# A change to a kernel

A Trainium2 kernel in raw Bass. Each change is traced through the code before it is run; then its result is given, and at the end why.

## The inputs

From the reference program:

~~~python
D_MODEL = 1024
BATCH = 1
SEQ = 1024
DEPTH = 1
DEC_BATCH = 8
DEC_SEQ = 1
PAST_LEN = 8192
PAGE_SIZE = 128
D_ATTN = D_MODEL // 2
D_CONV = D_MODEL // 2
N_HEADS = 8
HEAD_DIM = D_ATTN // N_HEADS
N_KV_HEADS = N_HEADS
N_IDX_HEADS = 8
IDX_DIM = 64
TOPK_MAX = 256
CONV_W = 31
N_BUCKETS = 32
MAX_DISTANCE = 128
Q_BLOCK = 128
EPS = 1e-6
D_IN_PROJ = 2 * D_ATTN + 2 * N_KV_HEADS * HEAD_DIM + N_IDX_HEADS * IDX_DIM + IDX_DIM + N_IDX_HEADS + 3 * D_CONV
kernel_name = "hymba_dsa_conformer_decode_step"
_drawn_inputs = setup_inputs
def setup_inputs(seed: int = 0) -> dict:
    key = jax.random.key(seed)
    ks = jax.random.split(key, 20)
    n_pages = PAST_LEN // PAGE_SIZE
    n_phys = (DEC_BATCH * n_pages * 5) // 4
    nrm = jax.random.normal
    f32 = jnp.float32
    x_prompt = nrm(ks[0], (BATCH, SEQ, D_MODEL), f32)
    x_sample = nrm(ks[1], (DEC_BATCH, DEC_SEQ, D_MODEL), f32)
    cache_k = nrm(ks[2], (DEPTH, n_phys, PAGE_SIZE, N_KV_HEADS, HEAD_DIM), f32)
    cache_v = nrm(ks[3], (DEPTH, n_phys, PAGE_SIZE, N_KV_HEADS, HEAD_DIM), f32)
    cache_k_idx = nrm(ks[4], (DEPTH, n_phys, PAGE_SIZE, IDX_DIM), f32)
    state_conv = 0.5 * nrm(ks[5], (DEPTH, DEC_BATCH, CONV_W - 1, D_CONV), f32)
    page_table = jax.random.permutation(ks[6], n_phys)[:DEC_BATCH * n_pages].reshape(DEC_BATCH, n_pages).astype(jnp.int32)
    rel_bias = 0.5 * nrm(ks[7], (N_BUCKETS, N_HEADS), f32)
    norm_g = 1.0 + 0.05 * nrm(ks[8], (DEPTH, D_MODEL), f32)
    w_in = nrm(ks[9], (DEPTH, D_MODEL, D_IN_PROJ), f32) * (D_MODEL ** -0.5)
    q_norm_g = 1.0 + 0.05 * nrm(ks[10], (DEPTH, HEAD_DIM), f32)
    k_norm_g = 1.0 + 0.05 * nrm(ks[11], (DEPTH, HEAD_DIM), f32)
    dw_w = nrm(ks[12], (DEPTH, CONV_W, D_CONV), f32) * (CONV_W ** -0.5)
    dw_b = 0.02 * nrm(ks[13], (DEPTH, D_CONV), f32)
    ln_g = 1.0 + 0.05 * nrm(ks[14], (DEPTH, D_CONV), f32)
    ln_b = 0.02 * nrm(ks[15], (DEPTH, D_CONV), f32)
    w_out = nrm(ks[16], (DEPTH, D_ATTN + D_CONV, D_MODEL), f32) * ((D_ATTN + D_CONV) ** -0.5)
    return {'x_prompt': x_prompt, 'x_sample': x_sample, 'cache_k': cache_k, 'cache_v': cache_v,
            'cache_k_idx': cache_k_idx, 'state_conv': state_conv, 'page_table': page_table,
            'rel_bias': rel_bias, 'norm_g': norm_g, 'w_in': w_in, 'q_norm_g': q_norm_g,
            'k_norm_g': k_norm_g, 'dw_w': dw_w, 'dw_b': dw_b, 'ln_g': ln_g, 'ln_b': ln_b,
            'w_out': w_out}
def setup_inputs(seed=0):
    import zlib
    import numpy as np
    out = dict(_drawn_inputs(seed))
    spreads = {}
    factors = {'rel_bias': 3.054, 'q_norm_g': 8.0, 'dw_b': 5.588, 'ln_g': 3.714, 'ln_b': 8.0}
    for name, (base, spread) in spreads.items():
        noise = np.random.default_rng([zlib.crc32(name.encode()), seed]).standard_normal(out[name].shape)
        drawn = base * np.exp(spread * noise) if base else spread * noise
        out[name] = jnp.asarray(drawn.astype(out[name].dtype))
    for name, factor in factors.items():
        out[name] = (out[name] * factor).astype(out[name].dtype)
    return out
~~~

## The kernel

This version passes the check below. Parts that the changes do not touch are left out, as marked.

~~~python
import concourse.bass as bass
from concourse import mybir
F32 = mybir.dt.float32
BF16 = mybir.dt.bfloat16
U16 = mybir.dt.uint16
U32 = mybir.dt.uint32
I32 = mybir.dt.int32
ALU = mybir.AluOpType
ACT = mybir.ActivationFunctionType
AXX = mybir.AxisListType.X
P = 128
D = 1024
KC = D // P
SEQ = 1024
NT = SEQ // P
NB = 8
ROWS = SEQ + NB
H = 8
# ... lines 19 to 91 left out
class PsumPlan:
# ... lines 93 to 99 left out
        before = [(self.ds[u], self.n[u]) for u in self.units if self.n[u] and self.units[u] & self.units[unit]]
# ... lines 101 to 103 left out
    def full(self, tag):
        u, n = self.at[tag]
        return self.fs[u], n
    def drained(self, tag):
        u, n = self.at[tag]
        return self.ds[u], n
    def fill_sem(self, tag):
        return self.fs[self.at[tag][0]]
    def drain_sem(self, tag):
        return self.ds[self.at[tag][0]]
def build(nc, offs, x_prompt, x_sample, cache_k, cache_v, cache_ki, state_conv, page_table, rel_bias, norm_g,
# ... lines 115 to 129 left out
    def sb(name, shape, dt, off=None):
        return nc.alloc_sbuf_tensor_at(name, shape, dt, offset=region(nbytes(shape, dt)) if off is None else off)
    rXT = region(KC * ROWS * 4)
    rW = region(2 * KC * 512 * 4)
    rQK = region(2 * 4 * SEQ * 4)
    rV = region(NT * 512 * 4)
    rQI = region(4 * SEQ * 4)
    rGC = region(4 * SEQ * 4)
    rU = region(4 * (CW - 1 + SEQ) * 4)
    rSC = region(4480 * 4)
    rKI = region(SEQ * 4)
    rTP = region(H * BAND * 4)
    rKV = region(8256)
    xT = sb("xT", [P, KC, ROWS], F32, rXT)
    W = sb("W", [P, 2, KC, 512], F32, rW)
    xn = sb("xn", [P, NT, D], F32, rQK)
    cin = sb("cin", [P, 4, 1024], F32, rQK)
    ct = sb("ct", [P, 4, 1024], F32, rQK + 16384)
# ... lines 148 to 154 stand in the diff
    glua_r = sb("glua_r", [P, 2, 512], F32, rV + 12288)
    gaT = sb("gaT", [P, 4, SEQ], F32, rQI)
    gB = sb("gB", [P, D], F32, rGC)
    kiN = sb("kiN", [P, NT, 2, HD], F32, rGC + 4096)
    drelu = sb("drelu", [P, 2, 512], F32, rGC + 8192)
    Qb = sb("Qb", [P, 4, 2, 4, 8], F32, rGC + 12288)
    Wb = sb("Wb", [P, 4, 4, 4], F32, rGC + 13312)
    wrep = sb("wrep", [NB, 16, 8], F32, rGC + 13568)
    rows34 = sb("rows34", [CW + 3, 512], F32, rGC + 14080)
    kiS = sb("kiS", [NB, HD], F32, rGC + 16128)
    ctmp = sb("ctmp", [P, 2, SEQ], F32, rGC)
    gcT = sb("gcT", [P, 4, SEQ], F32, rGC)
    zsr = sb("zsr", [NB, 4, 512], F32, rGC)
    mk = sb("mk", [P, 2, 512], F32, rGC + 8192)
    stN = sb("stN", [120, 2, 512], F32, rGC + 8192)
# ... lines 170 to 174 left out
    uT = sb("uT", [P, 4, CW - 1 + SEQ], F32, rU)
    conv = uT[:, :, CW - 1:CW - 1 + SEQ]
    oneh = sb("oneh", [NBK, FW], F32, rSC)
    selnew = sb("selnew", [NB, P], F32, rSC + 1536)
    SC = sb("SC", [P, 4480], F32, rSC)
    kiT = sb("kiT", [P, SEQ], F32, rKI)
# ... lines 181 to 186 left out
    eqm = sb("eqm", [P, SEQ], BF16, rKV)
    junk = sb("junk", [P, SEQ], BF16, rKV + 4096)
    srow = sb("srow", [NB, 512], F32, rKV + 6176)
    KVr = sb("KVr", [P, 3, 512], F32, rKV)
    dE = sb("dE", [P, SEG + 1], F32, rQK)
    dC = sb("dC", [P, SEG + 1], F32, rQK + 2080)
    dM = sb("dM", [P, SEG + 1], F32, rQK + 4160)
    OH = sb("OH", [P, 2, TOPK], F32, rQK + 6240)
    OA = sb("OA", [P, TOPK], F32, rQK + 8288)
    iota = sb("iota", [P, TOPK], F32, rQK + 9312)
    rbB = sb("rbB", [P, NBK, H], F32, rQK + 10336)
    ge = sb("ge", [P, 16, NBK + 1], F32, rQK)
    ohb = sb("ohb", [P, 16, NBK], F32, rQK + 2144)
    pv3 = sb("pv3", [P, 16, NBK], F32, rQK + 11360)
    Pm = sb("Pm", [P, 3, 1024], F32, rXT)
    PTs = sb("PTs", [P, 4, 1024], F32, rXT + 12288)
    prod = sb("prod", [P, 512], F32, rXT + 28672)
    stP = sb("stP", [P, 240], F32, rXT + 30720)
    Pn = sb("Pn", [P, 2, NB, 32], F32, rXT + 28672)
    LG = sb("LG", [P, 2, NB, H], F32, rXT + 31680)
    kat = [rKI]
    def sk(name, shape, dt):
        o = kat[0]
        kat[0] += (nbytes(shape, dt) + 31) // 32 * 32
        assert kat[0] <= rKI + SEQ * 4
        return sb(name, shape, dt, o)
    rQZ = region(4 * P * 4)
# ... lines 214 to 220 stand in the diff
    NC = offs["selnew"][0]
    Cc = sb("Cc", [P, NC], F32)
    def const(k, rows=P):
        a, n = offs[k]
        return Cc[0:rows, a:a + n]
    ident = const("ident")
    rb = sb("rb", [NBK, H], F32)
    rb0 = sb("rb0", [NB, H], F32)
    gqB = sb("gqB", [P, 2, HD], F32)
    ss = sb("ss", [P, 16], F32)
    rst = sb("rst", [P, 16], F32)
    rtm = sb("rtm", [P, 16], F32)
    nss = sb("nss", [P, 8], F32)
    nrs = sb("nrs", [P, 8], F32)
    ntm = sb("ntm", [P, 8], F32)
# ... lines 236 to 256 left out
    c32 = sb("c32", [P, 4, 32], F32, rQK + 16384)
# ... lines 258 to 270 left out
    sums = sk("sums", [P, NT * H], F32)
    mn = sk("mn", [P, 4], F32)
    rs8 = sk("rs8", [P, 8], F32)
# ... lines 274 to 276 left out
    def sc(i):
        a = sum((j + 1) * P for j in range(2, i))
# ... lines 279 to 283 left out
    plan = PsumPlan(nc, units)
    bank = {u: min(b) for u, b in units.items()}
    def pt(tag):
        return ps[:, bank[plan.at[tag][0]], :]
# ... lines 288 to 338 left out
    vv_in = [sem(f"vv_in{i}") for i in range(4)]
    st_in = sem("st_in")
    made = {n: sem(n) for n in (
        "equals_counted", "chosen_counted", "rank_selectors", "cache_rows", "own_key_flags", "key_bias", "decode_u", "decode_conv", "own_logit",
        "logits", "logit_max", "logits_exp", "probs", "probs_cleared", "own_value", "row_masked", "row_scales", "keys_used")}
    kv_in = [sem(f"kv_in{i}") for i in range(3)]
    v_used = sem("v_used")
    exp_done = sem("exp_done")
    pv_done = sem("pv_done")
    at_ready = sem("at_ready")
    row_sums = sem("row_sums")
    lnc = sem("ln_centered")
    lnq = sem("ln_squared")
    lnn = sem("ln_normed")
    lna = sem("ln_act")
# ... lines 354 to 360 stand in the diff
    QI_PIECES = [2, 5, 8, 11, 0, 1, 3, 4, 6, 7, 9, 10]
    def piece_rows(m):
# ... lines 363 to 369 stand in the diff
    ACT_BLOCKS = (7, 6, 4, 2)
    DVE_BLOCKS = (5, 3)
# ... lines 372 to 382 stand in the diff
        return min(len(DURING_SEARCH), (r + 1) * 33 // 32)
    def zn_stored(n):
        return 16 * sum(1 for j in range(n % 2, n + 1, 2) if NORMED[j][0] == "k")
    block = nc.Block()
    block.__enter__()
    @block.tensor
    def _(pe):
        seen = {}
        def wait(s, v):
            if seen.get(s.name, 0) < v:
                seen[s.name] = v
                pe.wait_ge(s, v)
        def begin(tag, unit):
            for s, v in plan.take(tag, unit):
                wait(s, v)
            return pt(tag)
        def mm(out, lhsT, rhs, start=True, stop=True):
            return nc.tensor.matmul(out, lhsT, rhs, start=start, stop=stop)
        def tr(out, in_, n=P):
            return nc.tensor.transpose(out, in_, ident[0:n, 0:n])
        wait(const_in, 16)
        for t in range(NT):
            wait(x_normed, t + 1)
            for half in range(2):
                o = begin(("xt", t, half), f"b{(2 * t + half) % 4}")
                for k in range(4):
                    last = tr(o[:, k * P:(k + 1) * P], xn[:, t, (4 * half + k) * P:(4 * half + k + 1) * P])
                last.then_inc(plan.fill_sem(("xt", t, half)), 1)
        wait(x_normed, NT + 1)
        o = begin(("xt", NT, 0), "b4")
        for k in range(KC):
            last = tr(o[:, k * NB:(k + 1) * NB], xs[:, k * P:(k + 1) * P], NB)
        last.then_inc(plan.fill_sem(("xt", NT, 0)), 1)
        wait(chan_in, 16 * 4)
        o = begin("chw", "b5")
        for c in range(4):
            last = tr(o[:, c * (CW + 3):(c + 1) * (CW + 3)], rows34[:, c * P:(c + 1) * P], CW + 3)
        last.then_inc(plan.fill_sem("chw"), 1)
        ring = [0]
        def natural(g, t):
# ... lines 423 to 428 left out
            o = begin(("z", g, t), f"b{ring[0] % 4}")
# ... lines 430 to 432 left out
            last.then_inc(plan.fill_sem(("z", g, t)), 1)
        def transposed(g, m):
# ... lines 435 to 437 left out
            o = begin(("zt", g, m), f"b{ring[0] % 4}")
# ... lines 439 to 441 left out
            last.then_inc(plan.fill_sem(("zt", g, m)), 1)
        def back_to_rows(g):
            for m in range(2, PIECES, 3):
                wait(*plan.drained(("zt", g, m)))
            o = begin(("z", g, NT), f"b{ring[0] % 4}")
            ring[0] += 1
            for c in range(4):
                last = tr(o[0:NB, c * P:(c + 1) * P], sx[:, c, :])
            last.then_inc(plan.fill_sem(("z", g, NT)), 1)
        def ki_transpose(t):
            wait(*plan.drained(("z", "kw", t)))
            o = begin(("kt", t), f"b{4 + t % 2}")
            tr(o[:, 0:P], kiN[:, t, :, :].rearrange("p a d -> p (a d)")).then_inc(plan.fill_sem(("kt", t)), 1)
# ... lines 455 to 460 left out
        o = begin("tp", "b4")
        mm(o[0:H, 0:FW], rb[0:NBK, 0:H], oneh[:, :]).then_inc(plan.fill_sem("tp"), 1)
        def last_rows(c):
            wait(u_done, 3 * c + 3)
            o = begin("cp", "b6") if c == 0 else pt("cp")
            last = tr(o[0:CW - 1, c * P:(c + 1) * P], uT[:, c, SEQ:SEQ + CW - 1])
            last.then_inc(plan.fill_sem("cp") if c == 3 else last_rows_read, 1)
# ... lines 468 to 473 left out
        def index_operands():
            wait(srow_done, 1)
            o = begin("Qb", "b4")
# ... lines 477 to 482 left out
            last.then_inc(plan.fill_sem("Qb"), 1)
            wait(wb_ready, 1)
            o = begin("Wb", "b5")
            mm(o[:, 0:16], wrep[:].rearrange("b a h -> b (a h)"), const("selpb", NB)).then_inc(plan.fill_sem("Wb"), 1)
        def own_score():
            wait(snew_ready, 1)
            o = begin("sn", "b6")
            mm(o[:, 0:1], selnew[:, :], sn[:, 8:9]).then_inc(plan.fill_sem("sn"), 1)
        for j, m in enumerate(QI_PIECES):
# ... lines 492 to 496 left out
            if j == 5:
                wait(made["decode_u"], 1)
                o = begin("urow", "b7")
                for c in range(4):
                    last = tr(o[0:NB, c * P:(c + 1) * P], sT[:, 1, c, :])
                last.then_inc(plan.fill_sem("urow"), 1)
# ... lines 503 to 506 left out
        def weigh(n):
            wait(drelu_done, n + 1)
            wait(*plan.drained("Wb"))
            o = begin(("dw", n), "b7")
            mm(o[0:16, :], Wb[:, n // 2].rearrange("p a b -> p (a b)"), drelu[:, n % 2, :]).then_inc(plan.fill_sem(("dw", n)), 1)
        def cached(n):
            wait(qb_ready, 1)
            o = begin(("ds", n), f"b{4 + n % 2}")
# ... lines 515 to 522 left out
            nc.tensor.matmul(ps[0:1, 6, 0:1], ident[0:1, 0:1], ident[0:1, 0:1], start=True, stop=True) \
                .then_inc(plan.fill_sem(("ds", n)), 1)
# ... lines 525 to 529 left out
        for n, (i, h) in enumerate(INDEX_STEPS):
            wait(qz_ready, n + 1)
            begin(("ix", i, h), ("SA", "SB")[n % 2])
# ... lines 533 to 537 left out
            last.then_inc(plan.fill_sem(("ix", i, h)), 1)
# ... lines 539 to 547 left out
        def equal_before():
            wait(made["equals_counted"], 1)
            o = begin("eqoff", "b6")
            mm(o[:, 0:1], const("strict"), dC[:, SEG:SEG + 1]).then_inc(plan.fill_sem("eqoff"), 1)
        def chosen_before():
            wait(made["chosen_counted"], 1)
            o = begin("off", "b7")
            mm(o[:, 0:1], const("strict"), dC[:, SEG:SEG + 1]).then_inc(plan.fill_sem("off"), 1)
        def rank_row(s):
            wait(made["rank_selectors"], 1)
            b, tl = RANKED[s]
            r = 32 * (b // 2)
            o = begin(("gr", s), f"b{6 + s % 2}")
            mm(o[:, :], OH[r:r + 32, b % 2, tl * P:(tl + 1) * P], dM[r:r + 32, 0:SEG]).then_inc(plan.fill_sem(("gr", s)), 1)
        def rank_pages(q):
            o = begin(("pages", q), f"b{6 + q % 2}")
            for s in range(4 * q, 4 * q + 4):
                b, tl = s // 2, s % 2
                r = 32 * (b // 2)
                last = mm(o[:, (s - 4 * q) * 5:(s - 4 * q) * 5 + 5], OH[r:r + 32, b % 2, tl * P:(tl + 1) * P], PTf[r:r + 32, :])
            last.then_inc(plan.fill_sem(("pages", q)), 1)
        def norm_transpose(n):
            g, t = NORMED[n]
# ... lines 571 to 573 left out
            o = begin(("tr", g, t), f"b{4 + n % 2}")
            for c in range(4):
                last = tr(o[:, c * P:(c + 1) * P], zN[:, n % 2, c * P:(c + 1) * P])
            last.then_inc(plan.fill_sem(("tr", g, t)), 1)
        def mean_of(tag, c_ap, n, unit, stat):
            o = begin((stat, tag), unit)
            for c in range(4):
                last = mm(o[:, 0:n], const("mean"), c_ap[:, c], c == 0, c == 3)
            last.then_inc(plan.fill_sem((stat, tag)), 1)
        def sl(half):
            return slice(half * 512, (half + 1) * 512)
        def row_variances(half):
            wait(lnq, half + 1)
            o = begin(("vc", half), f"b{6 + half}")
            for j in range(4):
                for c in range(4):
                    last = mm(o[:, j:j + 1], lnsq[:, c, j * P:(j + 1) * P], const("mean")[:, 0:1], c == 0, c == 3)
            last.then_inc(plan.fill_sem(("vc", half)), 1)
        def spread_rows(half):
            wait(made["row_scales"], 1)
            o = begin(("rs", half), f"b{6 + half}")
# ... lines 595 to 597 left out
            last.then_inc(plan.fill_sem(("rs", half)), 1)
        for n, (g, t) in enumerate(NORMED):
# ... lines 600 to 610 left out
                rank_pages(2 * (n - 9))
                rank_pages(2 * (n - 9) + 1)
            if n == 11:
                wait(taps_done, NTAP)
                mean_of(0, conv[:, :, sl(0)], 512, "b6", "mn")
                mean_of(1, conv[:, :, sl(1)], 512, "b7", "mn")
            if n in (13, 15):
                row_variances((n - 13) // 2)
            if n == 17:
                spread_rows(0)
                spread_rows(1)
        for n in range(len(NORMED) - 3, len(NORMED)):
            norm_transpose(n)
        tcount = [0]
        def t_unit():
            tcount[0] += 1
# ... lines 627 to 633 stand in the diff
            for e in range(2):
                begin(("S", 2 * p + e), units_[e])
            o = [pair_of(("S", 2 * p + e), L) for e in range(2)]
            for a in range(0, L, 512):
                b = min(a + 512, L)
                for e in range(2):
                    r = slice(64 * e, 64 * e + 64)
                    last = mm(o[e][:, a:b], qT[r, h // 2, i * P:(i + 1) * P], kT[r, h // 2, a:b])
                    if b == L:
                        last.then_inc(plan.fill_sem(("S", 2 * p + e)), 1)
        def probs_transpose(n, grp):
            i, h = STEPS[n]
            wait(exp_done, n + 1)
            o = begin(("pt", n, grp), t_unit())
            for kb in range(grp, min(grp + 4, i + 1)):
                last = tr(o[:, (kb - grp) * P:(kb - grp + 1) * P], Pm[:, n % 3, kb * P:(kb + 1) * P])
            last.then_inc(plan.fill_sem(("pt", n, grp)), 1)
        def values(p):
            i, h = STEPS[2 * p]
            if h == 0:
                begin(("o", i), "b6")
            o = pt(("o", i))[:, h // 2 * P:(h // 2 + 1) * P]
            for kb in range(i + 1):
                for e in range(2):
                    n = 2 * p + e
                    if kb % 4 == 0:
                        wait(*plan.drained(("pt", n, kb)))
                    last = mm(o[64 * e:64 * e + 64, :], V[:, kb, (h + e) * HD:(h + e + 1) * HD], PTs[:, n % 4, kb * P:(kb + 1) * P],
                              kb == 0, kb == i)
            if h == H - 2:
# ... lines 664 to 676 stand in the diff
            for c in range(4):
# ... lines 678 to 717 stand in the diff
                q = V_AT.index(n)
                half, tl = q // 2, q % 2
                if tl == 0:
                    wait(*plan.drained("pT"))
                    begin(("pv", half), "b7")
                o = pt(("pv", half))
                for g in range(4):
                    wait(vv_in[g], 16 * (q + 1))
# ... lines 726 to 732 stand in the diff
                for c in range(4):
                    for half in range(2):
                        last = mm(o[:, c * NB + 4 * half:c * NB + 4 * half + 4], zsr[:, 2, c * P:(c + 1) * P],
                                  ident[0:NB, 4 * half:4 * half + 4], True, False)
                        last = mm(o[:, c * NB + 4 * half:c * NB + 4 * half + 4], mk[:, half, c * P:(c + 1) * P],
                                  const("quad"), False, True)
                last.then_inc(plan.fill_sem("mixa"), 1)
        wo = W[:].rearrange("p a k n -> p (a k n)").rearrange("p (k n) -> p k n", n=D)
        def project(u, k, unit):
            t, half = Y[u]
            rows = P if t < NT else NB
# ... lines 744 to 750 stand in the diff
            elif k < 4:
                m = qT[:, k, t * P:(t + 1) * P]
            else:
                m = conv[:, k - 4, t * P:(t + 1) * P]
            last = mm(pt(("y", u))[0:rows, :], m, wo[:, k, sl(half)], k == 0, k == KC - 1)
            if k == KC - 1:
                last.then_inc(plan.fill_sem(("y", u)), 1)
        PAIRS = len(STEPS) // 2
        for p in range(PAIRS + 2):
            if p < PAIRS:
                scores(p)
            if 1 <= p <= PAIRS:
                for n in (2 * p - 2, 2 * p - 1):
                    for grp in range(0, STEPS[n][0] + 1, 4):
                        probs_transpose(n, grp)
            if p >= 2:
                values(p - 2)
            for n in (2 * p, 2 * p + 1):
                decode_piece(n)
                for q in range(Y_RATE * (n - Y_FROM), Y_RATE * (n - Y_FROM + 1)):
                    if 0 <= q < KC * YEARLY:
                        project(q // KC, q % KC, f"b{1 + 2 * (q // KC % 2)}")
            if p % 4 == 1 and p > 4:
                spread_sums(p // 4 - 1)
        for u in range(YEARLY, len(Y)):
# ... lines 776 to 778 left out
    def _(act):
# ... lines 780 to 797 left out
        copy(xT[:, :, SEQ:ROWS], pt(("xt", NT, 0))[:, 0:KC * NB].rearrange("p (k n) -> p k n", k=KC), ("xt", NT, 0))
# ... lines 799 to 919 left out
        def norm_out(n):
            g, t = NORMED[n]
            if t < NT:
# ... lines 923 to 928 left out
                copy(dst[:, :, t * P:(t + 1) * P], pt(("tr", g, t)).rearrange("p (c n) -> p c n", c=4), ("tr", g, t),
# ... lines 930 to 942 left out
        for n, (g, t) in enumerate(NORMED):
# ... lines 944 to 952 left out
            if n == 10:
                squares(0, half_of(0), lnsq)
            if n == 13:
                act.wait_ge(*plan.full(("vc", 0)))
                squares(1, half_of(1), lnsq)
        for n in range(len(NORMED) - 3, len(NORMED)):
            norm_out(n)
        def exps(n):
            i, h = STEPS[n]
            L = (i + 1) * P
            act.wait_ge(*plan.drained(("S", n)))
            nc.scalar.activation(Pm[:, n % 3, 0:L], Pm[:, n % 3, 0:L], ACT.Exp, bias=mn[:, n % 4:n % 4 + 1], scale=-1.0,
                                 accum_out=sums[:, n:n + 1]).then_inc(exp_done, 1)
        def probs_out(n):
            i, h = STEPS[n]
            for grp in range(0, i + 1, 4):
                w = min(4, i + 1 - grp) * P
# ... lines 970 to 991 stand in the diff
            if n >= 2:
                probs_out(n - 2)
            if n < len(STEPS):
                exps(n)
            if 2 <= n < 4:
                silus(n - 2, half_of(n - 2))
            decode_piece(n)
    @block.vector
    def _(v):
        steps = [0]
        vec = nc.vector
        def link(ins):
            steps[0] += 1
            ins.then_inc(chain_s, 1)
            v.wait_ge(chain_s, steps[0])
# ... lines 1007 to 1043 left out
        def taps(lo, hi):
            for m in range(lo, hi):
# ... lines 1046 to 1052 left out
                src = uT[:, c, j:j + SEQ]
# ... lines 1054 to 1197 left out
        def positions(s):
            b, tl = RANKED[s]
# ... lines 1200 to 1202 left out
            vec.tensor_scalar(pv3[:].rearrange("p a b -> p (a b)"), pt(("gr", s)), const("rank")[:, tl:tl + 1], 0.0, ALU.is_le, ALU.add,
                              accum_out=pos[:, tl * 8 + b:tl * 8 + b + 1]).then_inc(plan.drain_sem(("gr", s)), 1)
# ... lines 1205 to 1238 left out
        def norm(n):
            g, t = NORMED[n]
# ... lines 1241 to 1248 left out
            if n >= 2:
                g2, t2 = NORMED[n - 2]
                if t2 < NT:
                    v.wait_ge(*plan.full(("tr", g2, t2)))
# ... lines 1253 to 1278 left out
        for n in range(len(NORMED)):
# ... lines 1280 to 1299 left out
                center(1, 1, half_of(conv, 1), 512)
            if n == 14:
                for half in range(2):
                    tag = ("vc", half)
                    v.wait_ge(*plan.full(tag))
                    vec.tensor_scalar(ss[:, 4 * half:4 * half + 4], pt(tag)[:, 0:4], EPS, None, ALU.add).then_inc(plan.drain_sem(tag), 1)
                    v.wait_ge(*plan.drained(tag))
                rsqrt(rst[:, 0:8], ss[:, 0:8], rtm[:, 0:8])
                vec.memset(dsc[:, 4:5], 0.0).then_inc(made["row_scales"], 1)
        def decode_piece(n):
            if n == 11:
                v.wait_ge(zs_in, 16 * 2)
                v.wait_ge(zn_ready, len(NORMED))
                link(vec.memset(s64[:], 0.0))
                link(vec.tensor_tensor(zsr[:, 3, :], zq[:, :], zsr[:, 1, :], ALU.mult))
# ... lines 1315 to 1324 stand in the diff
                    link(vec.reduce_sum(cS[:, c, :], sp, AXX))
                    link(vec.scalar_tensor_tensor(cS[:, c, :], sT[:, 1, c, :], chw[:, c, CW - 1:CW], cS[:, c, :], ALU.mult, ALU.add))
# ... lines 1327 to 1367 stand in the diff
                link(vec.tensor_scalar(s64[:, 7:8], s64[:, 0:1], -1.0, 1.0, ALU.mult, ALU.add))
                link(vec.tensor_tensor(own, own, s64[:, 7:8], ALU.mult))
# ... lines 1370 to 1383 stand in the diff
                vr = zsr[:, 2, :].rearrange("p (h d) -> p h d", h=H)
                vec.tensor_tensor(vr, vr, pn8[:, 8:16].unsqueeze(2).broadcast_to([NB, H, HD]), ALU.mult).then_inc(made["own_value"], 1)
            if n in (V_AT[1] + 1, V_AT[3] + 1):
                half = n // V_AT[3]
                v.wait_ge(*plan.drained(("st", 1)))
                v.wait_ge(*plan.full(("pv", half)))
                vec.tensor_tensor(mk[:, half, :].rearrange("p (h d) -> p h d", h=H), pt(("pv", half)).rearrange("p (h d) -> p h d", h=H),
# ... lines 1391 to 1404 stand in the diff
            v.wait_ge(*plan.full(("o", i)))
            v.wait_ge(*plan.drained(("rr", i)))
            vec.tensor_tensor(qT[:, :, i * P:(i + 1) * P], g, pt(("o", i)).rearrange("p (c n) -> p c n", c=4), ALU.mult).then_inc(plan.drain_sem(("o", i)), 1)
            v.wait_ge(*plan.drained(("o", i)))
            vec.memset(dsc[:, 3:4], 0.0).then_inc(at_ready, 1)
        def scale_rows(half):
            c_ap = half_of(conv, half)
            v.wait_ge(*plan.full(("rs", half)))
            vec.tensor_tensor(c_ap, c_ap, pt(("rs", half)).unsqueeze(1).broadcast_to([P, 4, 512]), ALU.mult) \
                .then_inc(plan.drain_sem(("rs", half)), 1)
            v.wait_ge(*plan.drained(("rs", half)))
            vec.memset(dsc[:, 6:7], 0.0).then_inc(lnn, 1)
        def residual(u):
            t, half = Y[u]
            r = P if t < NT else NB
            v.wait_ge(x_again[u % 2], 16 * (u // 2 + 1))
            v.wait_ge(*plan.full(("y", u)))
            vec.tensor_tensor(resid[u % 2][0:r, :], resid[u % 2][0:r, :], pt(("y", u))[0:r, :], ALU.add).then_inc(plan.drain_sem(("y", u)), 1)
        for m in range(PIECES - 4, PIECES):
            v.wait_ge(*plan.drained(("zt", "gc", m)))
        v.wait_ge(zn_out[0], zn_stored(16))
        v.wait_ge(zn_out[1], zn_stored(17))
        v.wait_ge(tp_in, 16)
        for n, (i, h) in enumerate(STEPS):
# ... lines 1429 to 1438 stand in the diff
            if n >= 3:
                i3 = STEPS[n - 3][0]
                v.wait_ge(*plan.full(("pt", n - 3, i3 // 4 * 4)))
            vec.tensor_tensor_reduce(out=Pm[:, n % 3, 0:L], in0=s, in1=m, scale=1.0, scalar=3.0e38, op0=ALU.add, op1=ALU.min,
                                     accum_out=mn[:, n % 4:n % 4 + 1]).then_inc(plan.drain_sem(("S", n)), 1)
            if n < 2:
                scale_rows(n)
            if n in (4, 6):
                half = (n - 4) // 2
                gate(half, half_of(conv, half), half_of(gcT, half), half_of(conv, half))
            decode_piece(n)
            if n in Y_ADD:
# ... lines 1451 to 1457 stand in the diff
        pool = nc.gpsimd
        pool.memset(qz[:].rearrange("p a b n -> p (a b n)"), 0.0).then_inc(pool_step, 1)
        pool.memset(uT[:, :, 0:CW - 1], 0.0).then_inc(uzero_done, 1)
        g.wait_ge(pidx_ready, 1)
        pages_ap = cache_ki.rearrange("a n (c k) d -> (a n c) (k d)", c=8)
        def load_cached(n):
            for ch in range(4 * n, 4 * n + 4):
                if n == 0:
                    for t in range(NT):
                        for half in range(2):
                            g.wait_ge(*plan.full(("xt", t, half)))
                else:
                    g.wait_ge(ct_ready, ch - 3)
                pool.indirect_dma_start(out=cin[:, ch % 4, :], out_offset=None, in_=pages_ap,
                                        in_offset=bass.IndirectOffsetOnAxis(ap=pidx[:, ch % 8, ch // 8:ch // 8 + 1], axis=0),
# ... lines 1473 to 1487 left out
            load_cached(n)
        loaded(8)
        pool.memset(cmask, 0.0).then_inc(pool_step, 1)
        g.wait_ge(pool_step, 2)
        pool.affine_select(out=cmask[:, P:2 * P], in_=cmask[:, P:2 * P], compare_op=ALU.is_ge, fill=-MASKED, base=0,
                           pattern=[[-1, P]], channel_multiplier=1).then_inc(pool_step, 1)
        for i in range(2, NT):
            g.wait_ge(relu_used, (i - 1) * H)
            d = sc(i)[:, i * P:(i + 1) * P]
            pool.affine_select(out=d, in_=d, compare_op=ALU.is_ge, fill=NEG, base=0, pattern=[[-1, P]],
                               channel_multiplier=1).then_inc(causal_done, 1)
        def fetch(src, col, dst, done):
            pool.indirect_dma_start(out=dst, out_offset=None, in_=src.rearrange("a n k h d -> (a n k) (h d)"),
                                    in_offset=bass.IndirectOffsetOnAxis(ap=idx[:, col:col + 1], axis=0),
                                    bounds_check=NPHYS * PAGE - 1, oob_is_err=False).then_inc(done, 16)
# ... lines 1503 to 1509 stand in the diff
                g.wait_ge(made["keys_used"], s - 2)
            fetch(cache_k, (s % 2) * 8 + s // 2, KVr[:, s % 3, :], kv_in[s % 3])
        g.wait_ge(made["keys_used"], 16)
# ... lines 1513 to 1519 stand in the diff
            if k == 0 and q == 2:
                g.wait_ge(*plan.full(("pv", 0)))
            fetch(cache_v, q % 2 * 8 + 4 * (q // 2) + k, vslot[k], vv_in[k])
    @block.sync
    def _(sp):
        nstore = [0]
        def keep(dst, src):
            sp.dma_start(dst, src).then_inc(store, 16)
            nstore[0] += 1
        for t in range(2):
            sp.dma_start(xn[:, t, :], x_prompt[0, t * P:(t + 1) * P, :]).then_inc(x_in[t], 16)
        sp.dma_start(gB[:, :], norm_g[0:1, :].broadcast_to([P, D])).then_inc(small_in, 16)
        sp.dma_start(rb[:, :], rel_bias).then_inc(small_in, 16)
        sp.dma_start(gqB[:, 0, :], kg[0:1, :].broadcast_to([P, HD])).then_inc(small_in, 16)
        sp.dma_start(gqB[:, 1, :], qg[0:1, :].broadcast_to([P, HD])).then_inc(small_in, 16)
# ... lines 1535 to 1593 left out
        for n, (g, t) in enumerate(NORMED):
# ... lines 1595 to 1611 left out
        for half in range(2):
            sp.dma_start(stN[:, half, :], state_conv[0, 4 * half:4 * half + 4].rearrange("b w c -> (b w) c")).then_inc(st_in, 16)
        sp.wait_ge(at_ready, 2)
        def load_again(u):
            t, half = Y[u]
# ... lines 1617 to 1621 left out
        sp.wait_ge(*plan.full(("qb", 7)))
# ... lines 1623 to 1625 left out
        for u, (t, half) in enumerate(Y):
# ... lines 1627 to 1631 left out
            if u + 2 < len(Y):
                sp.wait_ge(y_out[u % 2], 16 * (u // 2 + 1))
                load_again(u + 2)
        for k in range(2):
            sp.wait_ge(y_out[k], 16 * (len(Y) // 2))
# ... lines 1637 to 1640 left out
OUTS = [(1, SEQ, D), (NB, 1, D), (1, 1, SEQ, H, HD), (1, 1, SEQ, H, HD), (1, 1, SEQ, HD), (1, 1, CW - 1, 512),
# ... lines 1642 to 1660 left out
~~~

## The check

Each version is built for the chip and then run in the instruction-level simulator with its race detector on. The run must end, and the outputs must be finite and agree with the reference within bounds. A version can fail by a data race, a semaphore race, a deadlock, NaN or inf, wrong values, a read of memory that it has not written, or a refusal by the build. The simulator fills memory that was never written with NaN and refuses most reads of bytes that still belong to an earlier tile. The race detector takes semaphore waits and drains, with what follows from them, as order. Queue order serves between TensorE's matmuls and transposes, except in the row-tile case below; on another engine it does not order a compute instruction's write after an earlier compute instruction's read, whatever the distance. It also counts as data races, when nothing orders them, two engines on one PSUM bank and 32-partition quadrant, reads included; two matmuls from different row tiles of one tiling mode into one bank and quadrant; and two Pool instructions in which different Q7 cores both read or both write the same 16 partitions, the cores being counted from each operand's start partition. A wait on an engine's compute instruction covers its earlier compute instructions. Most reads of SBUF or PSUM bytes last written under another tensor's name are refused, padding included.

## Change 1, to the kernel above

~~~diff
--- before.py
+++ after.py
@@ -148,7 +148,7 @@
     sgj = sb("sgj", [P, 4, SEQ], BF16, rQK)
     qT = sb("qT", [P, 4, SEQ], F32, rQK)
     meq = sb("meq", [P, SEQ], BF16, rQK + 13408)
-    lnsq = sb("lnsq", [P, 4, SEQ], F32, rQK)[:, :, 512:SEQ]
+    lnsq = sb("lnsq", [P, 4, SEQ], F32, rQK)[:, :, 0:512]
     kT = sb("kT", [P, 4, SEQ], F32, rQK + 16384)
     V = sb("V", [P, NT, 512], F32, rV)
     qiT = sb("qiT", [P, 4, SEQ], F32, rQI)
@@ -214,7 +214,7 @@
     qz = sb("qz", [P, 2, 2, P], F32, rQZ)
     resid = [sb("resid0", [P, 512], F32, rQZ), sb("resid1", [P, 512], F32, rKV + 6144)]
     zq = sb("zq", [NB, 512], F32, rQZ)
-    vrow = sb("vrow", [P, 512], F32, rSC)
+    vrow = sb("vrow", [P, 512], F32, rSC + 12800)
     vslot = [KVr[:, 0, :], KVr[:, 1, :], KVr[:, 2, :], vrow[:, :]]
     mcum = sb("mcum", [P, SEQ], U16, rQZ)
     SD = sb("SD", [P, SEG + 1], F32)
@@ -354,7 +354,7 @@
     mixc_done = sem("mixc_done")
     x_again = [sem(f"x_again{i}") for i in range(2)]
     y_out = [sem(f"y_out{i}") for i in range(2)]
-    NORMED = [(g, t) for g in ("k", "q") for t in range(NT + 1)]
+    NORMED = [("k", t) for t in range(NT + 1)] + [("q", t) for t in list(range(NT - 1, -1, -1)) + [NT]]
     ROW_GROUPS = ["qi", "v"]
     THIRD = ROWS // 3
     PIECES = 12
@@ -363,7 +363,7 @@
         a = m % 3 * THIRD
         return a, min(THIRD, SEQ - a)
     RANKED = [(b, tl) for tl in range(2) for par in range(2) for b in range(par, NB, 2)]
-    STEPS = [(i, h) for i in range(NT) for h in range(H)]
+    STEPS = [(i, h) for i in range(NT - 1, -1, -1) for h in range(H)]
     INDEX_STEPS = [(i, h) for i in range(2, NT) for h in range(H)]
     DURING_SEARCH = [("v", m) for m in range(9)] + [("ga", m) for m in range(PIECES)] + [("gc", m) for m in range(PIECES)]
     BITS = 31
@@ -372,11 +372,11 @@
     NA = len(ACT_BLOCKS)
     DVE_CHUNKS = [0, 1, 2, 3]
     NTAP = len(DVE_CHUNKS) * CW
-    V_AT = [34, 38, 42, 46]
-    Y = [(t, half) for t in [0, 1, NT] + list(range(2, NT)) for half in range(2)]
-    YEARLY = 4
-    Y_FROM, Y_RATE = 16, 2
-    Y_ADD = [max(22, Y_FROM + (8 * u + 7) // Y_RATE) for u in range(YEARLY)]
+    V_AT = [37, 41, 45, 49]
+    Y = [(t, half) for t in list(range(NT - 1, 0, -1)) + [NT, 0] for half in range(2)]
+    YEARLY = 8
+    Y_FROM, Y_RATE = 34, 2
+    Y_ADD = [Y_FROM + (8 * u + 7) // Y_RATE + 1 for u in range(YEARLY)]
     def cached_before(n):
         return min(8, (n + 1) // 5)
     def evacuated_after(r):
@@ -627,7 +627,8 @@
             return f"b{4 + tcount[0] % 2}"
         def scores(p):
             i, h = STEPS[2 * p]
-            wait(*plan.drained(("tr", "k", i)))
+            for kb in range(i + 1):
+                wait(*plan.drained(("tr", "k", kb)))
             wait(*plan.drained(("tr", "q", i)))
             units_ = ("b0", "b2") if i < 4 else ("SA", "SB")
             L = (i + 1) * P
@@ -664,13 +665,13 @@
                 last.then_inc(plan.fill_sem(("o", i)), 1)
             else:
                 last.then_inc(pv_done, 1)
-        def spread_sums(i):
-            wait(row_sums, i + 1)
-            o = begin(("rr", i), t_unit())
+        def spread_sums(j):
+            wait(row_sums, j + 1)
+            o = begin(("rr", NT - 1 - j), t_unit())
             for h in range(H):
                 r = 64 * (h % 2)
                 last = mm(o[r:r + 64, h // 2 * P:(h // 2 + 1) * P], rs8[:, h:h + 1].broadcast_to([P, HD]), ident)
-            last.then_inc(plan.fill_sem(("rr", i)), 1)
+            last.then_inc(plan.fill_sem(("rr", NT - 1 - j)), 1)
         def small_transposes(tag, src, sem_v, n_in, width):
             wait(*sem_v)
             o = begin(tag, "b7")
@@ -678,40 +679,40 @@
                 last = tr(o[:, c * width:(c + 1) * width], src[:, c * P:(c + 1) * P], n_in)
             last.then_inc(plan.fill_sem(tag), 1)
         def decode_piece(n):
-            if n in (14, 15):
-                small_transposes(("st", n - 14), stN[:, n - 14, :], (st_in, 32), 120, 120)
-            if n == 19:
+            if n in (18, 19):
+                small_transposes(("st", n - 18), stN[:, n - 18, :], (st_in, 32), 120, 120)
+            if n == 23:
                 wait(made["decode_conv"], 1)
                 mean_of("s", cS, NB, "b7", "mn")
-            if n == 21:
+            if n == 25:
                 wait(lnq, 3)
                 mean_of("s", cSq, NB, "b7", "vr")
-            if n < 16 and n % 2 == 0:
-                b = n // 2
+            if 2 <= n < 18 and n % 2 == 0:
+                b = n // 2 - 1
                 wait(zn_ready, len(NORMED))
-                o = begin(("qb", b), ("b1", "b3")[b % 2])
+                o = begin(("qb", b), "b7")
                 mm(o[:, :], ident[0:NB, b:b + 1].broadcast_to([NB, P]), zq[:, :]).then_inc(plan.fill_sem(("qb", b)), 1)
-            if n == 24:
+            if n == 27:
                 wait(made["own_key_flags"], 1)
                 o = begin("isn", "b7")
                 mm(o[0:64, 0:1], isn8[:].rearrange("p a h -> p (a h)"), const("e127")).then_inc(plan.fill_sem("isn"), 1)
-            if n == 25:
+            if n == 28:
                 wait(made["own_logit"], 1)
                 o = begin("ln", "b7")
                 mm(o[0:64, 0:8], const("s64", NB), pn8[:, 0:8]).then_inc(plan.fill_sem("ln"), 1)
-            if n == 27:
+            if n == 30:
                 wait(made["logits"], 1)
                 o = begin("lt", "b7")
                 for tl in range(2):
                     last = tr(o[0:64, tl * P:(tl + 1) * P], LG[:, tl].rearrange("p b h -> p (b h)"))
                 last.then_inc(plan.fill_sem("lt"), 1)
-            if n == 31:
+            if n == 34:
                 wait(made["probs"], 1)
                 o = begin("pT", "b7")
                 for tl in range(2):
                     last = tr(o[:, tl * 64:(tl + 1) * 64], LT[:, tl * P:(tl + 1) * P], 64)
                 last.then_inc(plan.fill_sem("pT"), 1)
-            if n == 32:
+            if n == 35:
                 o = begin("pn", "b7")
                 mm(o[0:NB, 0:8], const("s64t", 64), s64[:, 8:16]).then_inc(plan.fill_sem("pn"), 1)
             if n in V_AT:
@@ -726,7 +727,7 @@
                 for g in range(4):
                     last = mm(o[32 * g:32 * g + 32, :], Pn[:, tl, 4 * half + g, :], vslot[g], tl == 0, tl == 1)
                 last.then_inc(plan.fill_sem(("pv", half)) if tl == 1 else v_used, 1)
-            if n == 48:
+            if n == 52:
                 wait(made["own_value"], 1)
                 wait(made["row_masked"], 2)
                 o = begin("mixa", "b7")
@@ -744,7 +745,7 @@
             if k == 0:
                 wait(wout_in, 16)
                 wait(mixc_done, 3 if t == NT else 2)
-                wait(*(plan.drained("mixa") if t == NT else (at_ready, t + 1)))
+                wait(*(plan.drained("mixa") if t == NT else (at_ready, NT - t)))
                 begin(("y", u), unit)
             if t == NT:
                 m = mixS[:, k, :]
@@ -970,22 +971,22 @@
                 if n >= 4:
                     p = n // 2 - 2
                     if p % 4 == 3:
-                        act.wait_ge(*plan.full(("o", p // 4)))
+                        act.wait_ge(*plan.full(("o", STEPS[2 * p][0])))
                     else:
                         act.wait_ge(pv_done, p - p // 4 + 1)
                 copy(PTs[:, n % 4, grp * P:grp * P + w], pt(("pt", n, grp))[:, 0:w], ("pt", n, grp))
         def decode_piece(n):
-            if n in (15, 16):
-                half = n - 15
+            if n in (19, 20):
+                half = n - 19
                 copy(stT[:, :, half * 120:(half + 1) * 120], pt(("st", half))[:, 0:480].rearrange("p (c r) -> p c r", c=4), ("st", half))
-            if n == 20:
+            if n == 24:
                 squares(2, cS, cSq)
-            if n == 23:
+            if n == 27:
                 silus(2, cS)
-            if n == 29:
+            if n == 32:
                 act.wait_ge(made["logit_max"], 1)
                 nc.scalar.activation(LT[:, :], LT[:, :], ACT.Exp, bias=s64[:, 3:4], accum_out=s64[:, 4:5]).then_inc(made["logits_exp"], 1)
-            if n == 32:
+            if n == 35:
                 act.wait_ge(made["probs_cleared"], 1)
                 copy(Pn[:, :, :, 0:H], pt("pT")[:, 0:P].rearrange("p (t b h) -> p t b h", t=2, b=NB), "pT")
         for n in range(len(STEPS) + 2):
@@ -1315,10 +1316,10 @@
                 v.wait_ge(own_bias_in, 16)
                 link(vec.reduce_sum(pn8[:, 0:8], zsr[:, 3, :].rearrange("p (h d) -> p h d", h=H), AXX))
                 vec.scalar_tensor_tensor(pn8[:, 0:8], pn8[:, 0:8], HD ** -0.5, rb0[:, :], ALU.mult, ALU.add).then_inc(made["own_logit"], 1)
-            if n in (17, 18):
+            if n in (21, 22):
                 for half in range(2):
                     v.wait_ge(*plan.drained(("st", half)))
-                for c in (0, 1) if n == 17 else (2, 3):
+                for c in (0, 1) if n == 21 else (2, 3):
                     sp = stP[:].rearrange("p (b w) -> p b w", b=NB)
                     link(vec.tensor_tensor(sp, stT[:, c, :].rearrange("p (b w) -> p b w", b=NB),
                                            chw[:, c, 0:CW - 1].unsqueeze(1).broadcast_to([P, NB, CW - 1]), ALU.mult))
@@ -1327,41 +1328,42 @@
                     last = vec.tensor_scalar(cS[:, c, :], cS[:, c, :], chw[:, c, CW:CW + 1], None, ALU.add)
                     if c < 3:
                         link(last)
-                if n == 18:
+                if n == 22:
                     last.then_inc(made["decode_conv"], 1)
-            if n == 19:
+            if n == 23:
                 center(2, "s", cS[:], NB)
-            if n == 22:
+            if n == 26:
                 spread("s", cS[:], NB, rS[:, 0, :], rS[:, 1, :])
-            if n == 24:
+            if n == 28:
                 gate(2, cS[:], sT[:, 3], mixS[:, 4:8, :])
-            if n < 16:
-                b, tl = n // 2, n % 2
+            if 2 <= n < 18:
+                r = n - 2
+                b, tl = r // 2, r % 2
                 v.wait_ge(*plan.full(("qb", b)))
-                v.wait_ge(kv_in[n % 3], 16 * (n // 3 + 1))
-                vec.tensor_tensor(prod[:], KVr[:, n % 3, :], pt(("qb", b)), ALU.mult).then_inc(made["keys_used"], 1)
-                v.wait_ge(made["keys_used"], n + 1)
+                v.wait_ge(kv_in[r % 3], 16 * (r // 3 + 1))
+                vec.tensor_tensor(prod[:], KVr[:, r % 3, :], pt(("qb", b)), ALU.mult).then_inc(made["keys_used"], 1)
+                v.wait_ge(made["keys_used"], r + 1)
                 last = vec.reduce_sum(LG[:, tl, b, :], prod[:].rearrange("p (h d) -> p h d", h=H), AXX)
                 if tl == 1:
                     last.then_inc(plan.drain_sem(("qb", b)), 1)
                     v.wait_ge(*plan.drained(("qb", b)))
                 else:
                     link(last)
-            if n == 16:
+            if n == 18:
                 vec.memset(Pn[:].rearrange("p t b h -> p (t b h)"), 0.0).then_inc(made["probs_cleared"], 1)
-            if n == 24:
+            if n == 27:
                 vec.scalar_tensor_tensor(LG[:].rearrange("p t b h -> p (t b h)"), LG[:].rearrange("p t b h -> p (t b h)"), HD ** -0.5,
                                          LB[:].rearrange("p t b h -> p (t b h)"), ALU.mult, ALU.add).then_inc(made["logits"], 1)
                 v.wait_ge(*plan.full("isn"))
                 vec.tensor_copy(s64[:, 0:1], pt("isn")[0:64, 0:1]).then_inc(plan.drain_sem("isn"), 1)
-            if n == 25:
+            if n == 28:
                 v.wait_ge(*plan.full("ln"))
                 v.wait_ge(*plan.drained("isn"))
                 vec.tensor_tensor(s64[:, 16:24], pt("ln")[0:64, 0:8], const("i64h", 64), ALU.mult).then_inc(plan.drain_sem("ln"), 1)
                 v.wait_ge(*plan.drained("ln"))
                 link(vec.reduce_sum(s64[:, 1:2], s64[:, 16:24], AXX))
             own = LT[:, TOPK - 1:TOPK]
-            if n == 27:
+            if n == 30:
                 v.wait_ge(*plan.full("lt"))
                 vec.tensor_copy(LT[:, :], pt("lt")[0:64, 0:TOPK]).then_inc(plan.drain_sem("lt"), 1)
                 v.wait_ge(*plan.drained("lt"))
@@ -1370,14 +1372,14 @@
                 link(vec.scalar_tensor_tensor(own, s64[:, 1:2], s64[:, 0:1], own, ALU.mult, ALU.add))
                 link(vec.reduce_max(s64[:, 2:3], LT[:, :], AXX))
                 vec.tensor_scalar(s64[:, 3:4], s64[:, 2:3], -1.0, None, ALU.mult).then_inc(made["logit_max"], 1)
-            if n == 30:
+            if n == 33:
                 v.wait_ge(made["logits_exp"], 1)
                 link(vec.reciprocal(s64[:, 5:6], s64[:, 4:5]))
                 link(vec.tensor_scalar(LT[:, :], LT[:, :], s64[:, 5:6], None, ALU.mult))
                 link(vec.tensor_tensor(s64[:, 6:7], own, s64[:, 0:1], ALU.mult))
                 link(vec.tensor_tensor(own, own, s64[:, 6:7], ALU.subtract))
                 vec.tensor_scalar(s64[:, 8:16], const("i64h", 64), s64[:, 6:7], None, ALU.mult).then_inc(made["probs"], 1)
-            if n == 33:
+            if n == 36:
                 v.wait_ge(*plan.full("pn"))
                 vec.tensor_copy(pn8[:, 8:16], pt("pn")[0:NB, 0:8]).then_inc(plan.drain_sem("pn"), 1)
                 v.wait_ge(*plan.drained("pn"))
@@ -1391,14 +1393,15 @@
                                   const("head").unsqueeze(2).broadcast_to([P, H, HD]), ALU.mult).then_inc(plan.drain_sem(("pv", half)), 1)
                 v.wait_ge(*plan.drained(("pv", half)))
                 vec.memset(dsc[:, 4:5], 0.0).then_inc(made["row_masked"], 1)
-            if n == 49:
+            if n == 53:
                 v.wait_ge(*plan.full("mixa"))
                 vec.tensor_tensor(mixS[:, 0:4, :].rearrange("p c b -> p (c b)"), pt("mixa")[:, 0:32], sT[:, 2].rearrange("p c b -> p (c b)"),
                                   ALU.mult).then_inc(plan.drain_sem("mixa"), 1)
-        def invert_sums(i):
-            v.wait_ge(exp_done, (i + 1) * H)
-            vec.reciprocal(rs8[:], sums[:, i * H:(i + 1) * H]).then_inc(row_sums, 1)
-        def attn_out(i):
+        def invert_sums(j):
+            v.wait_ge(exp_done, (j + 1) * H)
+            vec.reciprocal(rs8[:], sums[:, j * H:(j + 1) * H]).then_inc(row_sums, 1)
+        def attn_out(j):
+            i = NT - 1 - j
             g = gaT[:, :, i * P:(i + 1) * P]
             v.wait_ge(*plan.full(("rr", i)))
             vec.tensor_tensor(g, g, pt(("rr", i)).rearrange("p (c n) -> p c n", c=4), ALU.mult).then_inc(plan.drain_sem(("rr", i)), 1)
@@ -1429,10 +1432,10 @@
             L = (i + 1) * P
             bw = min(BAND, L)
             m = sc(i) if i >= 2 else (cmask[:, P:2 * P] if i == 0 else cmask)
-            if h == 2 and i >= 1:
-                invert_sums(i - 1)
-            if h == 4 and i >= 1:
-                attn_out(i - 1)
+            if h == 2 and n >= H:
+                invert_sums(n // H - 1)
+            if h == 4 and n >= H:
+                attn_out(n // H - 1)
             v.wait_ge(*plan.full(("S", n)))
             s = pair_of(("S", n), L)
             link(vec.tensor_tensor(s[:, L - bw:L], s[:, L - bw:L], TP[:, h, BAND - bw:BAND], ALU.subtract))
@@ -1451,7 +1454,7 @@
                 residual(Y_ADD.index(n))
         invert_sums(NT - 1)
         attn_out(NT - 1)
-        for u in range(YEARLY, len(Y)):
+        for u in range(sum(1 for a in Y_ADD if a < len(STEPS)), len(Y)):
             residual(u)
     @block.gpsimd
     def _(g):
@@ -1503,7 +1506,7 @@
         g.wait_ge(made["cache_rows"], 1)
         for k in range(2):
             g.wait_ge(zn_out[k], zn_stored(16 + k))
-            g.wait_ge(*plan.full(("tr", "q", NT - 2 + k)))
+            g.wait_ge(*plan.full(("tr", "q", k)))
         g.wait_ge(zn_ready, len(NORMED))
         for s in range(16):
             if s >= 3:
@@ -1513,7 +1516,7 @@
         for s in range(16):
             q, k = s // 4, s % 4
             if q == 0 and k == 3:
-                for n in (4 * H - 2, 4 * H - 1):
+                for n in (H - 2, H - 1):
                     g.wait_ge(*plan.drained(("S", n)))
             if k == 0 and q in (1, 3):
                 g.wait_ge(v_used, q // 2 + 1)
~~~

### Trace

**Step 1. Inventory.**
- `lnsq`: window of each 4096-byte qT chunk moves from columns 512:1024 to 0:512.
- `vrow`: moves from rSC to rSC+12800, 2048 bytes.
- `NORMED`: q tiles descend 7..0, then NT. `STEPS`: i descends 7..0.
- `V_AT`, `Y`, `YEARLY` 8, `Y_FROM` 34, `Y_ADD`: new schedule on b1/b3.
- `scores`: waits for all k tiles up to i.
- `spread_sums`, `invert_sums`, `attn_out`: argument is now the block's rank j; tag is NT-1-j.
- Decode pieces on PE, ACT and DVE: shifted; `qb` goes from b1/b3 to b7, two steps later.
- `project`: `at_ready` NT-t. `probs_out`: wait on the `o` tag of pair p's i.
- Pool: `tr q k` waits, and S waits 6, 7 for `vrow`. Residual tail count changes.

**Step 2. lnsq against qT.** NORMED[9..16] is q with t = 7,6,5,4,3,2,1,0. `norm_transpose` and `norm_out` trail by three, as the tail `range(len(NORMED) - 3, ...)` shows. Outputs t=7..4 land in columns 512:1024, outside lnsq. The first overlap is t=3, index 13, transposed on PE in iteration 16. `row_variances(1)` is issued on PE in iteration 15. MATMULs complete in program order (the Trainium skill, TensorE page), so ACT's copy, consuming the full `tr q 3`, follows the last lnsq read. Index 12 writes columns 512:640 only. The overlay holds.

**Step 3. lnsq against the ranking tensors.** Columns 0:512 cover bytes 0-2048, 4096-6144, 8192-10240 and 12288-14336. That adds dE, dC, dM, OH, OA, iota, ge, ohb, pv3 and meq parts. PE reads dM and OH by iteration 10, and `mean_of` is issued at 11. Squaring follows centering, which needs that mean, so the PE reads are ordered. DVE reads precede centering if they sit before it in DVE's program; those lines are left out. Similarly t=7 now overlays parts of dC, ohb, OH and pv3. The final bias lines are not printed, and nothing printed shows a break.

**Step 4. vrow.** Summing (j+1)*128, sc(7) starts at element 3200, byte 12800, and ends at 4224 (16896). vrow ends at 14848, so it lies wholly in sc(7). The last reader of sc(7) is step n=7, whose `tensor_tensor_reduce` increments drained S(7). Pool waits for `(H - 2, H - 1)` = 6, 7. Later blocks down to i=2 use sc(6) downward, ending at element 3200; blocks 1 and 0 use `cmask`, from element 4224. Disjoint.

**Step 5. Pool's KVr overwrite of zN.** The last q transposes from the two slots are index 15 (t=1) and 16 (t=0). The wait `("tr","q",k)` for k=0,1 names both. `zn_stored` counts only "k" entries, whose order is unchanged. NT is covered by `zn_ready`, as far as printed.

**Step 6. Start of attention.** p=0 puts S(0), S(1) in SA, SB, with i=7 and L=1024; `take` collects every overlapping unit. `scores` waits for k 0..7 and q 7. V tiles 0..7 are now read at once by values(0): is there an order? It waits on drained pt(0), an ACT increment after exps(0), itself after DVE's S(0). Earlier ACT and DVE evacuations are thereby covered.
Four transposes at p=1 alternate b4, b5: pt(1,0) needs drained pt(0,0), given by ACT n=2, where `probs_out(0)` precedes `exps(2)`. That needs only the first two transposes. No cycle.

**Step 7. qb on b7.** The previous b7 user, rs(1), drains in `scale_rows(1)` at DVE n=1. PE opens qb(0) at n=2, after S(0..3) were issued. DVE uses it at n=2,3 with r=0,1; qb(1) at PE n=4 needs drained qb(0) at DVE n=3, whose S(3) and pt(0) exist by p=1. The last is qb(7) at PE 16, DVE 16 and 17. Pool waits `keys_used` s-2, matching r+1 counts. Pn overlays prod, and its memset at 18 follows prod's last read, closed by `v.wait_ge(*plan.drained(("qb", b)))`.

**Step 8. The rest of b7, in PE order.** st 18, 19 (ACT drains 19, 20); mean 23 (decode_conv DVE 22, drain DVE 23); variance 25 (ACT squares 24, drain DVE 26); isn 27 (DVE 27); ln 28 (DVE 28); lt 30 (DVE 30); pT 34 (probs DVE 33, after ACT exp 32; drain ACT 35); pn 35 (DVE 36).
The tight one is pn: PE at n=35 blocks until ACT 35. ACT needs pt(33), issued earlier in p=17, values(14) from p=16, and S(35) drained, whose scores were issued first in p=17. It proceeds. For st(1) at n=19, ACT 19 likewise needs S(19) and pt(17), both issued in p=9. gate(2) at DVE 28 needs silus at ACT 27, which follows spread at DVE 26.
Then pv at 37, 41, 45, 49: pv half 1 opens after DVE 42 drains half 0. `n // V_AT[3]` gives 42//49=0 and 50//49=1. mixa at 52 follows DVE 50, and DVE takes it at 53.

**Step 9. Sums and outputs.** At p=5 `spread_sums(0)` waits row_sums 1, set at DVE n=10, with exp_done 8; S(10), S(11) are already issued. attn_out(0) runs at DVE 12 before that step's S wait, and needs o(7), which values(3) filled at p=5. So a t_unit or b6 waiting on its drains does not close a circle. `sums[:, j*H...]` matches exp order. qT column i is overwritten after full o(i), when all its scores are done. The last spread, p=33, is j=7 with tag 0.

**Step 10. Early projections.** n=34 lies in i=3, where S uses b0, b2 and L=512. b1, b3 last belonged to SA/SB at n=30, 31, and `take` waits for their drains. u=0..7 are t=7,7,6,6,5,5,4,4, needing at_ready 1..4; the fourth comes at DVE 36, while u=6 starts at PE 58. Y_ADD = 38,42,46,50,54,58,62,66; fills end at PE 37,41,...,65. Unit reuse at PE 42 needs DVE 38, and at 62 needs DVE 58. Seven entries are below 64, so the tail starts at residual 7, none repeated or skipped. PE runs n to 67, finishing all 64 pieces. After attn_out(7), at_ready is 8, enough for t=0. NT still waits for mixa.

**Step 11. Longer rows early.** Pm now receives 1024 columns at n=0, and PTs at n=2. The visible neighbours prod, stP, Pn, LG start at 28672 or later, and PTs ends at 28672. Any hidden overlay in rXT is left out. S(0) full follows PE's last xT read.

**Step 12. Weighing.** No printed line yields a fault. The riskiest new access is the fetch into `vrow` over sc(7), closed by `for n in (H - 2, H - 1)` with the drained waits. Next is lnsq over qT, closed by PE order through full `tr q 3`. The residual risk lies in unprinted overlays of rQK during ranking and of rXT at the start. The forecast is a pass.

Verdict before the run: it passes the check (chance of passing: 83 in 100).

### Result

The version passed the check. It also gave the right result on a Trainium2 chip.

## Why change 1 passed

A near version deadlocked:

~~~text
DeadlockException: Deadlock detected!
simulate(): machine quiescent with 21 timeline(s) still parked — deadlock:
  core 0 I-1789: parked on SemWait { wait: SyncWait { sync_type: semaphore, id: 117, ant_name: Some("psum_drained_b7"), wait_mode: sem_ge_imm, wait_value: Some(23), wait_reg: None }, receive_overhead_ns: 29 }
  core 0 I-3919: parked on SemWait { wait: SyncWait { sync_type: semaphore, id: 119, ant_name: Some("psum_drained_SB"), wait_mode: sem_ge_imm, wait_value: Some(25), wait_reg: None }, receive_overhead_ns: 8 }
[cut]
~~~

From that version to this one (the hunks that bear on the fault; 3 others are left out):

~~~diff
--- before.py
+++ after.py
@@ -680,14 +680,14 @@
             last.then_inc(plan.fill_sem(tag), 1)
         def decode_piece(n):
-            if n in (17, 18):
-                small_transposes(("st", n - 17), stN[:, n - 17, :], (st_in, 32), 120, 120)
-            if n == 22:
+            if n in (18, 19):
+                small_transposes(("st", n - 18), stN[:, n - 18, :], (st_in, 32), 120, 120)
+            if n == 23:
                 wait(made["decode_conv"], 1)
                 mean_of("s", cS, NB, "b7", "mn")
-            if n == 24:
+            if n == 25:
                 wait(lnq, 3)
                 mean_of("s", cSq, NB, "b7", "vr")
-            if n < 16 and n % 2 == 0:
-                b = n // 2
+            if 2 <= n < 18 and n % 2 == 0:
+                b = n // 2 - 1
                 wait(zn_ready, len(NORMED))
                 o = begin(("qb", b), "b7")
@@ -1329,18 +1329,19 @@
                     if c < 3:
                         link(last)
-                if n == 21:
+                if n == 22:
                     last.then_inc(made["decode_conv"], 1)
-            if n == 22:
+            if n == 23:
                 center(2, "s", cS[:], NB)
-            if n == 25:
+            if n == 26:
                 spread("s", cS[:], NB, rS[:, 0, :], rS[:, 1, :])
-            if n == 27:
+            if n == 28:
                 gate(2, cS[:], sT[:, 3], mixS[:, 4:8, :])
-            if n < 16:
-                b, tl = n // 2, n % 2
+            if 2 <= n < 18:
+                r = n - 2
+                b, tl = r // 2, r % 2
                 v.wait_ge(*plan.full(("qb", b)))
-                v.wait_ge(kv_in[n % 3], 16 * (n // 3 + 1))
-                vec.tensor_tensor(prod[:], KVr[:, n % 3, :], pt(("qb", b)), ALU.mult).then_inc(made["keys_used"], 1)
-                v.wait_ge(made["keys_used"], n + 1)
+                v.wait_ge(kv_in[r % 3], 16 * (r // 3 + 1))
+                vec.tensor_tensor(prod[:], KVr[:, r % 3, :], pt(("qb", b)), ALU.mult).then_inc(made["keys_used"], 1)
+                v.wait_ge(made["keys_used"], r + 1)
                 last = vec.reduce_sum(LG[:, tl, b, :], prod[:].rearrange("p (h d) -> p h d", h=H), AXX)
                 if tl == 1:
~~~

The fragile place is the first `qb` on b7. Its previous user is `rs(1)`, which DVE drains only in `scale_rows(n)` at n=1. DVE also waits on full `qb(0)` inside `decode_piece`.

In the near version the condition is `if n < 16`. DVE at n=0 therefore waits for full `qb(0)`. PE at n=0 cannot fill it before `rs(1)` is drained, and that drain stands in DVE's n=1. The two wait on each other.

The message fits. The printed b7 uses before `qb(0)` are `urow` 1, `dw` 8, `off` 1, `gr` 8, `pages` 2, `mn` 1, `vc` 1 and `rs(1)` 1. They make 23, the value awaited by I-1789, likely PE. SB serves 24 of the 48 index steps, so 25 is `S(1)`. DVE drains that in the same unreached n=1, and I-3919 is likely ACT in `exps(1)`.

This version has `2 <= n < 18` with `b = n // 2 - 1` on PE and `r = n - 2` on DVE. DVE finishes n=0 and n=1, including `scale_rows(1)`, without any `qb`. PE then opens `qb(0)` at n=2.

In the earlier passing kernel `qb` sat on b1 and b3, so `("b1", "b3")[b % 2]` kept it clear of `rs(1)`. The rule comes from the code: the plan's drain wait before a unit is reused, and DVE's own program order.

The trace in hindsight. Step 7 decided it. It named `rs(1)` as the previous b7 user, its drain at DVE n=1 and `qb(0)` at PE n=2, exactly the order that the near version lacks. It did not spell out the cycle that an unshifted DVE wait at n=0 would close. Step 12 ranked `vrow` as the riskiest access, while the near run points to `qb`.



Steps 2, 3, 5, 6 and 11 leaned on left-out lines: the lag of `norm_transpose`, DVE's ranking reads, `zn_ready`, the V evacuations and hidden overlays in rQK and rXT. The simulator pass settles these doubts for the checker, and the chip run gave the right result.

To carry over. When a PSUM tag moves to another bank, find that bank's previous user and the step in which its drain is issued. Then check that the draining engine does not wait for the new tag in an earlier step.
